# A change to a kernel

A Trainium2 kernel in raw Bass. Each change is traced through the code before it is run; then its result is given, and at the end why.

## The inputs

From the reference program:

~~~python
D_MODEL = 1024
BATCH = 1
SEQ = 256
DEPTH = 2
DEC_BATCH = 8
DEC_SEQ = 1
PAST_LEN = 1024
PAGE_SIZE = 128
N_EVEN = (DEPTH + 1) // 2
N_ODD = DEPTH // 2
H_A = 8
HD_A = 64
GDN_CONV = 4
GDN_CHUNK = 64
H_B = 8
DK_B = 64
DV_B = 64
HGRN_CHUNK = 32
H_C = 8
HD_C = 64
MOBA_BLOCK = 256
MOBA_TOPK = 3
MOBA_QBLOCK = 64
N_BUCKETS = 32
MAX_DISTANCE = 128
S5_GROUPS = 32
S5_GROUP_CH = 16
S5_STATE = 64
N_MEM = 256
MEM_H = 4
MEM_HD = 128
D_FF = 2816
FFN_CONV = 3
EPS = 1e-6
EV_IN = 4 * H_A * HD_A + 2 * H_A + H_B * (2 * DK_B + 2 * DV_B)
OD_IN = 3 * H_C * HD_C + S5_GROUPS * S5_GROUP_CH
EV_OUT = H_A * HD_A + H_B * DV_B
OD_OUT = H_C * HD_C + S5_GROUPS * S5_GROUP_CH
kernel_name = 'hybrid_gdn_hgrn2_moba_s5_decoder_step'
~~~

The reference program's inputs, by name, type and shape:

~~~text
x_prompt: float32 [1, 256, 1024]
x_sample: float32 [8, 1, 1024]
state_gdn_conv: float32 [1, 8, 3, 1536]
state_gdn: float32 [1, 8, 8, 64, 64]
state_hgrn: float32 [1, 8, 8, 64, 64]
cache_moba_k: float32 [1, 80, 128, 8, 64]
cache_moba_v: float32 [1, 80, 128, 8, 64]
state_s5_re: float32 [1, 8, 32, 64]
state_s5_im: float32 [1, 8, 32, 64]
cache_mem_k: float32 [2, 8, 256, 4, 128]
cache_mem_v: float32 [2, 8, 256, 4, 128]
state_ffn_conv: float32 [2, 8, 2, 2816]
page_table: int32 [8, 8]
mem_prompt: float32 [1, 256, 1024]
rel_bias: float32 [32, 8]
hgrn_lb_raw: float32 [3, 512]
norm_mix: float32 [2, 1024]
norm_mem: float32 [2, 1024]
norm_memkv: float32 [2, 1024]
norm_ffn: float32 [2, 1024]
mem_wq: float32 [2, 1024, 512]
mem_wkv: float32 [2, 1024, 1024]
mem_gq: float32 [2, 128]
mem_gk: float32 [2, 128]
mem_wo: float32 [2, 512, 1024]
ffn_w_gu: float32 [2, 1024, 5632]
ffn_conv_w: float32 [2, 3, 2816]
ffn_conv_b: float32 [2, 2816]
ffn_w_down: float32 [2, 2816, 1024]
ev_w_in: float32 [1, 1024, 4112]
ev_w_out: float32 [1, 1024, 1024]
gdn_conv_w: float32 [1, 4, 1536]
gdn_A_log: float32 [1, 8]
gdn_dt_bias: float32 [1, 8]
gdn_norm: float32 [1, 64]
hgrn_norm: float32 [1, 64]
od_w_in: float32 [1, 1024, 2048]
od_w_out: float32 [1, 1024, 1024]
moba_gq: float32 [1, 64]
moba_gk: float32 [1, 64]
s5_A_re: float32 [1, 32, 64]
s5_A_im: float32 [1, 32, 64]
s5_log_dt: float32 [1, 32]
s5_B_re: float32 [1, 32, 64, 16]
s5_B_im: float32 [1, 32, 64, 16]
s5_C_re: float32 [1, 32, 16, 64]
s5_C_im: float32 [1, 32, 16, 64]
s5_D: float32 [1, 32, 16]
s5_glu_w: float32 [1, 512, 1024]
~~~

## The kernel

This version passes the check below. Parts that the changes do not touch are left out, as marked.

~~~python
import math
from contextlib import ExitStack
import numpy as np
import concourse.bass as bass
from concourse import mybir
F32 = mybir.dt.float32
I32 = mybir.dt.int32
R32 = mybir.dt.float32r
ALU = mybir.AluOpType
ACT = mybir.ActivationFunctionType
AX = mybir.AxisListType.X
D = 1024
KC = D // 128
L = 256
NS = 8
T = L + NS
H = 8
HC = 4
HD = 64
CHK = 128
NCH = L // CHK
HCK = 32
MH = 4
NM = 256
DFF = 2816
FT = DFF // 128
PAGES = 8
POOL_PAGES = 80
NT = 16
LS = L // 2
EPS = 1e-6
BIG = -1.0e30
LEV = 6
HB = CHK // 2
# ... lines 35 to 41 stand in the diff
MAGIC = 12582912.0
VEC = {}
_off = 0
for _name, _w in [("norm_mix", 16), ("norm_mem", 16), ("norm_memkv", 16), ("norm_ffn", 16), ("mem_gq", 2),
                  ("mem_gk", 2), ("ffn_w", 2 * 3 * FT), ("ffn_b", 2 * FT), ("conv_w", 48), ("gdn_norm", 1),
                  ("hgrn_norm", 1), ("moba_gq", 1), ("moba_gk", 1), ("lb", 12), ("s5_re", NT), ("s5_im", NT),
                  ("s5_dt", NT), ("s5_d", 4), ("small", 2), ("relb", H), ("relb0", 1), ("w_ab", KC * 40)]:
    VEC[_name] = _off
    _off += _w
VECW = _off
CON = {}
_off = 0
for _name, _w in [("ident", 128), ("ones", 128), ("bd", 128), ("neg", 128), ("i2", 64), ("lev", LEV * 64),
                  ("levt", LEV * 64),
                  ("selh", H * 128), ("selc", HC * 128), ("hotx", 512), ("hots", 1024),
                  ("cmask", 128), ("sel", 4 * H), ("psel", 4 * H), ("own", 4), ("off", 4)]:
    CON[_name] = _off
    _off += _w
CONW = _off
def constants():
    c = np.zeros((128, CONW), np.float32)
    p = np.arange(128)
    def put(name, a):
        c[:a.shape[0], CON[name]:CON[name] + a.shape[1]] = a
    put("ident", np.eye(128))
    put("ones", np.ones((128, 128)))
    put("bd", (p[:, None] // 64 == p[None] // 64) * 1.0)
    put("neg", np.where(p[None] >= p[:, None], 0.0, BIG))
    put("i2", (p[:, None] % 64 == np.arange(64)[None]) * 1.0)
    for l in range(LEV):
        b = 1 << l
# ... lines 73 to 100 left out
def make_plan():
# ... lines 102 to 156 left out
    G4 = [(t, par) for t in range(NCH) for par in range(2)]
    for g in G4:
        order.append(("KK", g))
    for g in G4:
        order.append(("X1", g))
    for l in range(1, LEV):
        for g in G4:
            order.append(("T1", l, g))
        for g in G4:
            order.append(("Z", l, g))
    for n, t in (("TL", 0), ("WL", 1)):
        for g in G4:
            order.append((n, g))
        order.extend([("QK", (t, par)) for par in range(2)])
    lin("ev_in_b", 1, 2, 2048)
    order.append(("u", 0))
    lin("ev_in_b", 2, 2, 2048, 1)
    order.extend([("o", 0, 0), ("o", 0, 1), ("S", "gdn", 0)])
    lin("ev_in_b", 3, 2, 2048, 2)
    order.extend([("ks", 0), ("ks", 1)])
    lin("ev_in_b", 4, 2, 2048, 3)
    order.extend([("u", 1), ("o", 1, 0), ("o", 1, 1), ("S", "gdn", 1)])
    lin("ev_in_b", 8, 2, 2048, 4)
    for i in range(HC):
        order.append(("su", "gdn", i))
    lin("ev_in_b", 12, 2, 2048, 8)
    order.append(("sO", "gdn"))
    lin("ev_in_b", 16, 2, 2048, 12, lambda m: order.append(("hn", "gdn", m - 12)))
# ... lines 185 to 187 left out
    for g in G4:
# ... lines 189 to 191 left out
    for g in G4:
# ... lines 193 to 256 left out
def build(nc, A):
# ... lines 258 to 271 left out
    for s, (kind, _, _, _, _) in enumerate(slots):
        seen[s % SLOTS] += 16 * (4 if kind == "page" else 1)
        slot_value.append(seen[s % SLOTS])
    with ExitStack() as ctx:
# ... lines 276 to 281 left out
        def sem(name):
            return ctx.enter_context(nc.semaphore(name))
# ... lines 284 to 305 left out
        sg = sb("sg", [128, HC, HD])
# ... lines 307 to 313 left out
        WORK = 22600
        work, work_r = split_sb("work", [128, WORK])
        def place(at, *dims, of=None):
            n = int(np.prod(dims))
            assert at + n <= WORK, (at, n)
            v = (work if of is None else of)[:, at:at + n]
            if len(dims) == 2:
                v = v.rearrange("p (a b) -> p a b", a=dims[0])
            if len(dims) == 3:
                v = v.rearrange("p (a b c) -> p a b c", a=dims[0], b=dims[1])
            if len(dims) == 4:
                v = v.rearrange("p (a b c d) -> p a b c d", a=dims[0], b=dims[1], c=dims[2])
            return v, at + n
        def cst(name, w=128, i=0, p=128):
            return con[0:p, CON[name] + i * w:CON[name] + (i + 1) * w]
# ... lines 329 to 332 left out
        ident, ones, bd = cst("ident"), cst("ones"), cst("bd")
        def four(ap):
            return ap.unsqueeze(1).broadcast_to([128, 4, 128])
# ... lines 336 to 340 left out
        def four64(ap):
            return ap.unsqueeze(1).broadcast_to([128, 4, 64])
        psum_full = sem("psum_full")
        psum_free = [sem(f"psum_free{i}") for i in range(NBANK)]
        ring_full = [sem(f"ring_full{i}") for i in range(SLOTS)]
        con2_in = sem("con2_in")
        (con_in, vec_in, x_in, pages_in, hist_in, memx_in, sgs_in, shs_in, fh_in, s5_in, bias_in) = [
            sem(n) for n in ("con_in", "vec_in", "x_in", "pages_in", "hist_in", "memx_in", "sgs_in", "shs_in",
                             "fh_in", "s5_in", "bias_in")]
        act_step, dve_step, pool_step = sem("act_step"), sem("dve_step"), sem("pool_step")
        msq_ready, pages_used = sem("msq_ready"), sem("pages_used")
        sq_ready, r_ready, h_ready = sem("sq_ready"), sem("r_ready"), sem("h_ready")
        dt_ready, gate_min, gate_written = sem("dt_ready"), sem("gate_min"), sem("gate_written")
        sum_ready, x2_in, h_normed, zg_ready = [sem(n) for n in ("sum_ready", "x2_in", "h_normed", "zg_ready")]
        hsq_ready, hr_ready, hn_done = sem("hsq_ready"), sem("hr_ready"), sem("hn_done")
        mix_ready, stored, sgs_out = sem("mix_ready"), sem("stored"), sem("sgs_out")
        pads_ready, lb_step, gate_rows, conv_done, silu_done = [
            sem(n) for n in ("pads_ready", "lb_step", "gate_rows", "conv_done", "silu_done")]
        cvo_ready, xt_ready, xt_clear, xt_wide = [
            sem(n) for n in ("cvo_ready", "xt_ready", "xt_clear", "xt_wide")]
        w_ready, sdec_ready, sst_ready = sem("w_ready"), sem("sdec_ready"), sem("sst_ready")
        fk_ready, lf_ready, dec_ready, exp_ready, hg_dve, hg_pool, att_zero, hq_ready = [
            sem(n) for n in ("fk_ready", "lf_ready", "dec_ready", "exp_ready", "hg_dve", "hg_pool", "att_zero", "hq_ready")]
        smax_ready, p_exp, p_ready = [sem(n) for n in ("smax_ready", "p_exp", "p_ready")]
        mx_ready, pp_ready, sel_ready, qz_ready, qz_clear = [
            sem(n) for n in ("mx_ready", "pp_ready", "sel_ready", "qz_ready", "qz_clear")]
        fpads, fconv_done, fsilu_done, fcopy_done = [
            sem(n) for n in ("fpads", "fconv_done", "fsilu_done", "fcopy_done")]
        wh_ready, wl_ready, xh_ready, xl_ready, ah_ready, al_ready, sq_used = [
            sem(n) for n in ("wh_ready", "wl_ready", "xh_ready", "xl_ready", "ah_ready", "al_ready", "sq_used")]
        bx_stored, qk_ready, s5h_in = sem("bx_stored"), sem("qk_ready"), sem("s5h_in")
        s5_par, s5_turned, s5_g, s5_end, s5_prod, s5_hs, s5_mats = [
# ... lines 373 to 379 stand in the diff
        hg_stored, mem_stored, ffn_stored, kv_stored = [
            sem(n) for n in ("hg_stored", "mem_stored", "ffn_stored", "kv_stored")]
        def full(eng, key):
            eng.wait_ge(psum_full, no[key] + 1)
        def drained(eng, key):
            eng.wait_ge(psum_free[no[key] % NBANK], no[key] // NBANK + 1)
        def drain(ins, key):
            return ins.then_inc(psum_free[no[key] % NBANK], 1)
        class Steps:
            def __init__(self, eng, s):
                self.eng, self.s, self.n = eng, s, 0
            def __call__(self, ins):
                self.n += 1
                ins.then_inc(self.s, 1)
                self.eng.wait_ge(self.s, self.n)
        norms = [k[1:] for k in order if k[0] == "ss"]
        xnorms = [n for n in norms if n[0] != "memkv"]
        hnorms = [n for n in norms if n[0] not in ("ffn", "mem")]
        square_of = lambda m: (hsq[:, 0, :], hsq[:, 1, :], tmp[:, 0, :], tmp[:, 1, :])[(m - 1) % 3 + 1 if m else 0]
        NORM_G = {"mix": "norm_mix", "memkv": "norm_memkv", "mem": "norm_mem", "ffn": "norm_ffn"}
        G4 = [(t, p) for t in range(NCH) for p in range(2)]
        MXN = {"mem0": 0, "moba": 2, "mem1": 7}
        QZN = {"mem0": 0, "moba": 1, "mem1": 2}
        SELN = {"mem0": 1, "moba": 2, "mem1": 3}
        zqkv, e = place(0, 12, 3 + T)
        qkv, e = place(e, 12, T)
        kb, e = place(e, HC, T)
        bk, e = place(e, HC, T)
        qe, e = place(e, HC, T)
        vb, e = place(e, HC, T)
        ke, e = place(e, HC, L)
        ketok, e = place(e, NCH, 512)
        vbtok, e = place(e, NCH, 512)
        qkd, e = place(e, 4, 512)
        ws1, _ = place(e - 2048, HC, NS, HD)
        gs, _ = place(e, 5, T)
        xx, _ = place(e, 4, 256)
        ws2, e = place(e, HC, NS, HD)
        dt_, e = place(e, 4, 512)
        rhst, e = place(e, 512)
        utok, e = place(e, 512)
        rmask, e = place(e, L)
        assert e <= WORK - HC * T
        zg, _ = place(WORK - HC * T, HC, T)
        mt, e2 = place(0, 4, 256)
        moff, _ = place(e2, 4, 256)
        sgs, _ = place(0, HC, NS, HD)
        flat = "p a b -> p (a b)"
        xw = sq[:, :, :].rearrange(flat)[:, 0:2048].rearrange("p (g n) -> p g n", g=4)
        t1, xt = [mix[:, :, :].rearrange(flat)[:, at:at + 1024].rearrange("p (g n) -> p g n", g=4)
                  for at in (0, 1024)]
        KB, BK, QE, VB, KE, QKD, XX = [3204 + 12 * T + n for n in (0, 4 * T, 8 * T, 12 * T, 16 * T, 16 * T + 3072,
                                                                   16 * T + 5120)]
        zq, _ = place(KB, HC, T)
        zh, _ = place(BK, HC, T)
        zi, _ = place(QE, HC, T)
        zf, _ = place(KE, HC, T)
        zk, e = place(KE + 4 * T, HC, T)
        fl, e = place(e, HC, L // HCK)
        assert e <= QKD
        lf, _ = place(VB, HC, L)
        bcs, _ = place(2048, HC, L)
        d1, e = place(XX + 2048, HC, L)
        d2, e = place(e, HC, L)
        qfs, e = place(e, HC, NS)
        qks, e = place(e, HC, NS)
        assert e <= WORK - HC * T, e
        qx, kx, qin, ko = lf, d1, bcs, d2
        attb, e = place(3204, 4, 512)
        hws2, _ = place(3204, HC, NS, HD)
        hkt, e = place(e, NCH, 512)
        assert e <= KB
        SH = [place(QKD + 256 * (k % 8), HC, HD)[0] for k in range(8)]
        hvt, _ = place(XX, NCH, 512)
        hws1, _ = place(XX, HC, NS, HD)
        shs, _ = place(0, HC, NS, HD)
        mh, _ = place(XX + 2048, KC, NM)
# ... lines 457 to 469 left out
        mck, _ = place(0, 2048)
        mh_lo, _ = place(XX + 2048, KC, NM, of=work_r)
        memx, mh_hi, xq_hi, xq_lo = (mix, h), (mix_r, h_r), (h_r, mix_r), sq_r
        hb_hi, hb_lo = sq_r, mix_r
        att_buf = {"mem0": (msb, mpt), "mem1": (msb, mpt)}
        act_, _ = place(0, FT, T)
# ... lines 476 to 487 left out
        for k in order:
            if k[0] == "lin" and k[1] in SPLIT_PIECES and (k[1] != "ev_in_b" or k[2] >= B_SPLIT):
# ... lines 490 to 504 left out
        kz, _ = place(e - 1024, HC, NS, 32)
# ... lines 506 to 549 left out
        def _(sp):
# ... lines 551 to 560 left out
            for s, (kind, name, i, w, _) in s_slots:
# ... lines 562 to 580 left out
                for j, page in enumerate(numbers):
                    sp.dma_start(dst[:, 512 * j:512 * (j + 1)].unsqueeze(1),
                                 pool[bass.ds(page, 1)].rearrange("a p n -> p a n")).then_inc(ring_full[s % SLOTS], 16)
        @block.gpsimd
        def _(pool):
            step = Steps(pool, pool_step)
            stores = [0]
            def store(dst, src, done=None):
                pool.dma_start(dst, src).then_inc(done or stored, 16)
                if not done:
                    stores[0] += 1
            step(nc.gpsimd.memset(rmask, 1.0))
            nc.gpsimd.memset(rmask.rearrange("p (k c) -> p k c", c=HCK)[:, :, 0:1], 0.0).then_inc(pads_ready, 1)
            nc.gpsimd.memset(zqkv[:, :, 0:3], 0.0).then_inc(pads_ready, 1)
            pool.dma_start(ch[:, :, :], A["gconv"]).then_inc(hist_in, 16)
            pool.wait_ge(hist_in, 16)
            drained(pool, ("lin", "ev_in_a", 11))
            nc.gpsimd.tensor_copy(cvo[:, :, 0:3], zqkv[:, :, 256:259])
            nc.gpsimd.tensor_copy(cvo[:, :, 3:19], ch[:, :, 8:24])
            nc.gpsimd.tensor_copy(cvo[:, :, 19:27], zqkv[:, :, 259:267]).then_inc(cvo_ready, 1)
            pool.wait_ge(cvo_ready, 1)
            store(A["o_gconv"], cvo[:, :, :])
            pool.wait_ge(con2_in, 16)
            nc.gpsimd.tensor_copy(xt.rearrange("p g (n k) -> p (g n) k", n=4),
                                  cst("i2", 64).unsqueeze(1).broadcast_to([128, 16, 64])).then_inc(xt_clear, 1)
            full(pool, ("ss", "mix", 0))
            pool.wait_ge(xt_clear, 1)
            nc.gpsimd.memset(xw[64:128], 0.0).then_inc(xt_clear, 1)
            pool.wait_ge(xt_clear, 2)
            for gi, g in enumerate(G4):
                drained(pool, ("Z", LEV - 1, g))
# ... lines 612 to 617 stand in the diff
            pool.wait_ge(w_ready, 1)
            nc.gpsimd.tensor_tensor(sgs, sgs, egc[:, :, 1:9].unsqueeze(3).broadcast_to([128, HC, NS, HD]),
                                    ALU.mult).then_inc(sdec_ready, 1)
            pool.wait_ge(sst_ready, 4)
            pool.dma_start(A["o_sgs"], sgs).then_inc(sgs_out, 16)
            pool.wait_ge(sgs_out, 16)
            full(pool, ("sO", "gdn"))
            pool.dma_start(shs, A["shs"]).then_inc(shs_in, 16)
            nc.gpsimd.memset(attb, 0.0).then_inc(att_zero, 1)
            for m in range(4):
                drained(pool, ("lin", "ev_in_b", m))
            pool.wait_ge(exp_ready, 4)
            pool.wait_ge(fk_ready, HC)
            nc.gpsimd.tensor_copy(fl, qin[:, :, HCK - 1::HCK]).then_inc(hg_pool, 1)
            pool.wait_ge(hg_pool, 1)
            nc.gpsimd.tensor_tensor(ko, ko, zk[:, :, 0:L], ALU.mult).then_inc(hg_pool, 1)
            nc.gpsimd.tensor_tensor(qin, qin, zq[:, :, 0:L], ALU.mult).then_inc(hg_pool, 1)
            full(pool, ("sO", "hgrn"))
            pool.dma_start(mix[:, :, 0:NM], A["memx"]).then_inc(memx_in, 16)
            nc.gpsimd.tensor_tensor(shs, shs, zf[:, :, L:T].unsqueeze(3).broadcast_to([128, HC, NS, HD]),
                                    ALU.mult).then_inc(sdec_ready, 1)
            full(pool, ("ho", G4[3]))
            drained(pool, ("lin", "ev_in_b", 11))
            nc.gpsimd.tensor_tensor(hws2, cst("i2", 64).unsqueeze(1).unsqueeze(1).broadcast_to([128, HC, NS, HD]),
                                    zi[:, :, L:T].unsqueeze(3).broadcast_to([128, HC, NS, HD]),
                                    ALU.mult).then_inc(w_ready, 1)
            drained(pool, ("kv", 7))
            store(A["o_hgrn"], SH[0], hg_stored)
            def memory_io(l):
                if l == 0:
                    pool.wait_ge(sst_ready, 8)
# ... lines 649 to 662 left out
            def ffn_rows(l):
# ... lines 664 to 667 left out
                for i in range(FT + 2):
# ... lines 669 to 672 left out
                    if i >= 2:
                        pool.wait_ge(ah_ready, l * FT + i - 1)
                        nc.gpsimd.tensor_tensor(act_lo[:, i - 2, :], act_[:, i - 2, :],
                                                act_hi[:, i - 2, :].bitcast(F32), ALU.subtract).then_inc(al_ready, 1)
# ... lines 677 to 706 left out
        def _(act):
# ... lines 708 to 713 left out
            def f(out, in_, func, **k):
                if func in (ACT.Ln, ACT.Exp):
                    log_exp_tables()
                elif func not in (ACT.Copy, ACT.Square, ACT.Identity):
                    table[0] = ""
                return nc.scalar.activation(out, in_, func, **k)
# ... lines 720 to 733 left out
            def squares(name, chunks=range(KC)):
                for m in chunks:
                    drained(act, ("lin", name, m))
                    f(sq[:, m, :], x[:, m, :], ACT.Square).then_inc(sq_ready, 1)
            def split_x(name, l, chunks):
                for m in chunks:
# ... lines 740 to 774 left out
            def copy_out(key, dst, src):
                full(act, key)
                drain(f(dst, src, ACT.Copy), key)
            def samples_out(dst, i):
                key = ("so", "moba", i)
                full(act, key)
                drain(f(dst[:, i // 2, :], bank(key)[:, :], ACT.Copy), key)
# ... lines 782 to 791 left out
            def head_exp_straight(name, i):
                pbuf, _ = att_buf[name]
# ... lines 794 to 802 left out
            def head_exp(name, i):
                pbuf, _ = att_buf[name]
# ... lines 805 to 812 left out
            def head_turned(name, i):
                _, ptb = att_buf[name]
                key = ("PT", name, i)
                full(act, key)
                drain(f(ptb[:, i % 2, :], bank(key)[:, :], ACT.Copy), key)
# ... lines 818 to 822 left out
            def pieces_high(name, m):
                s_ = slot_of[(name, m)]
                act.wait_ge(ring_full[s_ % SLOTS], slot_value[s_])
                for half in range(2):
                    n = piece_no[(name, m, half)]
                    if n >= SLOTS:
                        before = pieces[n - SLOTS]
                        if half:
                            full(act, ("lin",) + before[0:2])
                        else:
                            act.wait_ge(piece_used, n // 2 - 1)
                    o = (m % 2) * 1024 + 512 * half
                    f(piece_hi[n % SLOTS], ring[:, s_ % SLOTS, o:o + 512], ACT.Copy).then_inc(piece_high, 1)
# ... lines 836 to 875 left out
            drained(act, ("gr", HC - 1))
            for gi in range(4):
                f(dt_[:, gi, :], dt_[:, gi, :], ACT.Exp).then_inc(dt_ready, 1)
            act.wait_ge(lb_step, 1)
            f(lbt[:, 0:3, :], lbt[:, 0:3, :], ACT.Exp).then_inc(lb_step, 1)
            for t in range(NCH):
                copy_out(("trk", t), ketok[:, t, :], bank(("trk", t))[:, :])
                copy_out(("trv", t), vbtok[:, t, :], bank(("trv", t))[:, :])
            for gi, g in enumerate(G4):
                copy_out(("X1", g), xx[:, gi, :], bank(("X1", g))[:, 0:256])
            for l in range(1, LEV):
                for gi, g in enumerate(G4):
                    copy_out(("T1", l, g), t1[:, gi, :], bank(("T1", l, g))[:, 0:256])
            for gi, g in enumerate(G4):
                copy_out(("TL", g), t1[64:128, gi, :], bank(("TL", g))[64:128, 0:256])
            def o_copy(key, p, at, t):
                full(act, key)
                drain(f(oT[64 * p:64 * p + 64, :, t * 128:(t + 1) * 128],
                        blocks(key, 4, 64 * p, 64 * p + 64), ACT.Copy), key)
            def so_copy(name):
                copy_out(("sO", name), oT[:, :, L:T], bank(("sO", name))[:, 0:32].rearrange("p (c s) -> p c s", c=HC))
            def in_b(m):
                key = ("lin", "ev_in_b", m)
                b = bank(key)[:, 0:T]
                full(act, key)
                if m < 4:
                    drain(f(zq[:, m, :], b, ACT.Silu), key)
                elif m < 8:
                    f(zf[:, m - 4, :], b, ACT.Sigmoid)
                    drain(f(zk[:, m - 4, :], b, ACT.Sigmoid, scale=-1.0), key)
                elif m < 12:
# ... lines 907 to 915 stand in the diff
                    act.wait_ge(h_normed, 1)
                copy_out(("u", t), utok, bank(("u", t))[:, :])
# ... lines 918 to 934 stand in the diff
            pieces_high("ev_in_b", 9)
            act.wait_ge(w_ready, 2)
            act.wait_ge(fk_ready, HC)
            f(lf, zf[:, :, 0:L], ACT.Ln).then_inc(lf_ready, 1)
            for m in range(8, 12):
                in_b(m)
                pieces_high("ev_in_b", m + 2)
            so_copy("gdn")
            act.wait_ge(dec_ready, 2)
            f(qx, d1, ACT.Exp).then_inc(exp_ready, 1)
            act.wait_ge(exp_ready, 1)
            f(kx, d1, ACT.Exp, scale=-1.0).then_inc(exp_ready, 1)
            f(qin, bcs, ACT.Exp).then_inc(exp_ready, 1)
            f(ko, d2, ACT.Exp).then_inc(exp_ready, 1)
            def out_rows(name):
                def src(i):
                    drained(act, ("sO", name))
                    return oT[:, i, :]
                return src
            def last_in_b(i):
                in_b(12 + i)
                if i < 2:
                    pieces_high("ev_in_b", 14 + i)
            headnorm("gdn", HC, T, 1.0 / HD, out_rows("gdn"), last_in_b)
            for t in range(NCH):
                copy_out(("htk", t), hkt[:, t, :], bank(("htk", t))[:, :])
                copy_out(("htv", t), hvt[:, t, :], bank(("htv", t))[:, :])
            act.wait_ge(mix_ready, HC)
            for t, p in G4:
                o_copy(("ho", (t, p)), p, 0, t)
            for g in G4:
                drained(act, ("ho", g))
            headnorm("hgrn", HC, T, 1.0 / HD, out_rows("hgrn"))
            def memory_split(l, name):
# ... lines 969 to 973 left out
                for k in range(KC):
                    act.wait_ge(h_ready, KC * hnorms.index(("memkv", l)) + k + 1)
                    f(mh_hi[l][:, k, 0:NM], mh[:, k, :], ACT.Copy).then_inc(mh_high, 1)
                squares(name, (4,))
                pieces_high(f"memk{l}", 0)
                squares(name, (5,))
                pieces_high(f"memk{l}", 1)
                squares(name, (6, 7))
            memory_split(0, "ev_out")
            def memory(l):
# ... lines 984 to 988 left out
                def x_high(chunks):
                    full(act, ("lin", ("ev_out", "od_out")[l], KC - 1))
                    for k in chunks:
# ... lines 992 to 996 left out
                pieces_high(f"memk{l}", 2)
# ... lines 998 to 1000 left out
                pieces_high(f"memk{l}", 3)
                rows_out("memk", 2, mk, NM)
                pieces_high(f"wq{l}", 0)
                rows_out("memk", 3, mk, NM)
                pieces_high(f"wq{l}", 1)
# ... lines 1006 to 1008 left out
                headnorm(f"memk{l}", MH, NM, 1.0 / 128, key_rows,
                         lambda m: pieces_high(*((f"wq{l}", m + 2) if m < 2 else (f"memv{l}", m - 2))))
                for m in (0, 2):
# ... lines 1012 to 1015 left out
                    pieces_high(f"memv{l}", m // 2 + 2)
# ... lines 1017 to 1044 left out
            def weights_high(l, n):
# ... lines 1046 to 1051 left out
                f(w_hi[:, k % 2, 0:w], ring[:, s_ % SLOTS, 0:w], ACT.Copy).then_inc(wh_ready, 1)
            def ffn(l):
                n_ = norms.index(("ffn", l))
                norm(n_)
                for i in range(FT + 2):
# ... lines 1057 to 1064 left out
                    if i >= 2:
                        drained(act, ("lin", f"gu{l}", 2 * (i - 2) + 1))
                        f(act_hi[:, i - 2, :], act_[:, i - 2, :], ACT.Copy).then_inc(ah_ready, 1)
# ... lines 1068 to 1093 left out
            headnorm("moba", 8, T, 1.0 / HD, head_rows, meanwhile)
# ... lines 1095 to 1131 left out
            def inputs_out(i):
                if i >= 2:
                    act.wait_ge(s5_turned, i - 1)
                for m in range(2):
# ... lines 1136 to 1138 left out
                    f(xs[:, i % 2, m].rearrange("p q t -> p (q t)"), b[:, 0:L], ACT.Copy)
                    f(xt5[:, i % 2, m, 0, :], b[:, LS:L], ACT.Copy)
                    drain(f(xt5[:, i % 2, m, 1, :], b[:, 0:LS], ACT.Copy, scale=-1.0), key)
# ... lines 1142 to 1162 left out
        def _(pe):
# ... lines 1164 to 1285 left out
            def head_turn(name, i):
                pbuf, _ = att_buf[name]
# ... lines 1288 to 1294 left out
            def head_values(name, j, hd, vt):
                _, ptb = att_buf[name]
# ... lines 1297 to 1303 left out
            def state_update(name, w2, n):
                pe.wait_ge(w_ready, n)
# ... lines 1306 to 1331 left out
            def gate_rows_out(c):
# ... lines 1333 to 1336 left out
                for name, r, w in (("bcB", 0, T), ("bcG", 2, T), ("bcL", 3, L)):
                    b = begin((name, c))
                    end(mm(b[:, 0:w], cst("selc", i=c, p=8), gs[0:8, r, 0:w]))
                b = begin(("gr", c))
                for p in range(2):
                    ins = mm(b[:, p * L:(p + 1) * L], cst("selh", i=2 * c + p, p=8), gs[0:8, 4, 0:L])
# ... lines 1343 to 1351 left out
            for t in range(NCH):
                drained(pe, ("bcL", HC - 1))
                transposes(("trk", t), [ke[:, c, t * 128:(t + 1) * 128] for c in range(HC)])
                transposes(("trv", t), [vb[:, c, t * 128:(t + 1) * 128] for c in range(HC)])
# ... lines 1356 to 1372 left out
            for gi, g in enumerate(G4):
# ... lines 1374 to 1379 left out
            for l in range(1, LEV):
                for gi, g in enumerate(G4):
# ... lines 1382 to 1387 left out
                for gi, g in enumerate(G4):
# ... lines 1389 to 1397 left out
            for gi, g in enumerate(G4):
# ... lines 1399 to 1404 left out
            for gi, g in enumerate(G4):
                b = begin(("WL", g))
# ... lines 1407 to 1412 left out
            lin("ev_in_b", 0, KC, 2, h, T)
            pe.wait_ge(xt_wide, 4)
            for g in G4:
                drained(pe, ("WL", g))
            for t in range(NCH):
                ts = slice(t * 128, (t + 1) * 128)
                if t:
                    drained(pe, ("S", "gdn", t - 1))
                    b = [open_(("ks", p)) for p in range(2)]
                    for c in range(HC):
                        for p in range(2):
                            ps = slice(64 * p, 64 * p + 64)
                            ins = mm(b[p][:, c * 64:(c + 1) * 64], bk[ps, c, ts], sg[ps, c, :])
                            if c == HC - 1:
                                close(ins, ("ks", p))
                    lin("ev_in_b", 3, KC, 2, h, T)
# ... lines 1429 to 1434 left out
                if t == 0:
                    lin("ev_in_b", 1, KC, 2, h, T)
# ... lines 1437 to 1456 left out
                if t == 0:
                    lin("ev_in_b", 2, KC, 2, h, T)
            for m in range(4, B_SPLIT):
                lin("ev_in_b", m, KC, 2, h, T)
            def in_b_split(m):
                lin_pieces("ev_in_b", m, hb_hi, hb_lo, T,
                           None if m > B_SPLIT else lambda k: pe.wait_ge(hb_low, k + 1))
            for m in range(B_SPLIT, 8):
                in_b_split(m)
            state_update("gdn", ws2, 2)
            for m in range(8, 12):
                in_b_split(m)
            state_out("gdn", sgs, qkv, 1)
# ... lines 1470 to 1483 left out
            for t in range(NCH):
                ts = slice(t * 128, (t + 1) * 128)
                transposes(("htk", t), [ko[:, c, ts] for c in range(HC)])
                drained(pe, ("lin", "ev_in_b", 11))
# ... lines 1488 to 1660 left out
            for m in range(16):
# ... lines 1662 to 1664 left out
                if m == 2:
                    b = begin(("bx",))
                    pe.wait_ge(relb_ready, 2)
                    end(mm(b[0:8, :], relb[0:33, :], cst("hotx", 512, p=33)))
# ... lines 1669 to 1829 left out
        def _(dve):
            step = Steps(dve, dve_step)
            V = nc.vector
            def tt(out, a, b, op):
                return V.tensor_tensor(out, a, b, op)
# ... lines 1835 to 1845 left out
            def residual(name, chunks=range(KC)):
                for m in chunks:
# ... lines 1848 to 1871 left out
            def residual_split(name, l):
                for m in range(KC + 1):
                    if m < KC:
                        residual(name, (m,))
                    if m:
# ... lines 1877 to 1879 left out
                        stt(sq_lo[:, k, :], x[:, k, :], col("norm_ffn", KC * l + k), h_r[:, k, :].bitcast(F32),
                            ALU.mult, ALU.subtract).then_inc(xl_ready, 1)
            def pieces_low(name, m):
                s_ = slot_of[(name, m)] % SLOTS
                for half in range(2):
                    n = piece_no[(name, m, half)]
                    o = (m % 2) * 1024 + 512 * half
                    dve.wait_ge(piece_high, n + 1)
                    tt(ring_r[:, s_, o:o + 512], ring[:, s_, o:o + 512], piece_hi[n % SLOTS].bitcast(F32),
                       ALU.subtract).then_inc(piece_low, 1)
# ... lines 1890 to 1897 left out
            def head_steps(name, hd, scale):
                pbuf, _ = att_buf[name]
# ... lines 1900 to 1973 left out
            def s5_steps():
# ... lines 1975 to 1982 left out
                for out, a, b, c, d, op in ((cr, nr, lr, ai, li, ALU.add), (ci, ai, lr, nr, li, ALU.subtract)):
# ... lines 1984 to 1987 left out
            def lower_bound_max():
# ... lines 1989 to 1991 left out
                for i in range(3):
                    ins = tt(lbt[:, i, :], lb(i), lbt[:, 6, :], ALU.subtract)
# ... lines 1994 to 2009 left out
            def gate_decays():
# ... lines 2011 to 2013 left out
                for t in range(NCH):
                    ts = slice(t * 128, (t + 1) * 128)
                    step(V.tensor_tensor_scan(gs[0:8, 4, ts], cst("ones", p=8), gs[0:8, 1, ts], 0.0, ALU.mult, ALU.add))
# ... lines 2017 to 2025 left out
            def l2norm(chunks):
                headnorm("l2", chunks, T, lambda i: qkv[:, i, :], lambda i: HD ** -0.5 if i < 4 else 1.0,
# ... lines 2028 to 2049 left out
            for c in range(HC):
# ... lines 2051 to 2059 left out
                tt(vb[:, c, :], qkv[:, 8 + c, :], B, ALU.mult)
                drain(tt(kb[:, c, :], qkv[:, 4 + c, :], B, ALU.mult), ("bcB", c))
                drained(dve, ("bcB", c))
                tt(bk[:, c, :], kb[:, c, :], G, ALU.mult)
# ... lines 2064 to 2070 left out
                for gi, (t, p) in enumerate(G4):
                    ins = stt(dt_[:, gi, c * 128:(c + 1) * 128],
                              bank(("gr", c))[:, p * L + t * 128:p * L + (t + 1) * 128],
                              gcol[:, t, 2 * c + p:2 * c + p + 1], cst("neg"), ALU.subtract, ALU.add)
# ... lines 2075 to 2078 left out
            mask = lambda name, l: four64(cst(name, 64, l).bitcast(I32))
            dve.wait_ge(xt_clear, 2)
            for gi, g in enumerate(G4):
# ... lines 2082 to 2091 left out
            for l in range(1, LEV):
                for gi, g in enumerate(G4):
                    key = ("Z", l, g)
                    full(dve, key)
                    if l == 1:
                        dve.wait_ge(xt_ready, gi + 1)
                        drained(dve, ("X1", g))
                    else:
                        drained(dve, ("Z", l - 1, g))
                    b = bank(key)
                    V.copy_predicated(heads4(xt[:, gi, :]), mask("lev", l), heads4(b[:, 0:256]))
                    drain(V.copy_predicated(heads4(xx[:, gi, :]), mask("levt", l), heads4(b[:, 256:512])), key)
                if l > 1:
                    for k in (2 * l - 4, 2 * l - 3):
                        ins = tt(h[:, k, :], h[:, k, :], rs[:, :], ALU.mult)
            ins.then_inc(h_normed, 1)
            def scores_decayed(t):
                for p in range(2):
                    key = ("QK", (t, p))
                    full(dve, key)
                    drain(tt(qkd[:, 2 * t + p, :], bank(key)[:, :], dt_[:, 2 * t + p, :], ALU.mult), key)
            for gi, g in enumerate(G4):
                drained(dve, ("Z", LEV - 1, g))
                V.tensor_copy(block_of(xw, gi, 0, 0), half_of(xt, gi, 0))
            scores_decayed(0)
            for gi, g in enumerate(G4):
                full(dve, ("WL", g))
                drain(V.tensor_copy(block_of(xw, gi, 0, 1), heads4(bank(("WL", g))[0:64, 0:256])), ("WL", g))
            scores_decayed(1)
            full(dve, ("S", "gdn", 0))
            drain(V.tensor_copy(sg[:, :, :], bank(("S", "gdn", 0))[:, 0:256].rearrange("p (c v) -> p c v", c=HC)),
                  ("S", "gdn", 0))
            for p in range(2):
                full(dve, ("ks", p))
# ... lines 2126 to 2138 stand in the diff
                    full(dve, key)
                    drain(tt(w1[:, c], bank(key)[:, :].rearrange("p (s v) -> p s v", s=NS), bc3(k[:, c, L:T]),
                             ALU.mult), key)
            def state_sums(name, w1, st, n, heads=range(HC)):
                dve.wait_ge(sdec_ready, n)
# ... lines 2144 to 2161 stand in the diff
                return after
            for c in range(HC):
                drained(dve, ("lin", "ev_in_b", HC + c))
                V.tensor_scalar(zk[:, c, :], zk[:, c, :], lbt[:, 4, c:c + 1], None, ALU.mult)
                V.tensor_scalar(zf[:, c, :], zf[:, c, :], lbt[:, 4, c:c + 1], lbt[:, 3, c:c + 1],
                                ALU.mult, ALU.add).then_inc(fk_ready, 1)
                if c == 1:
                    pieces_low("ev_in_b", 8)
            pieces_low("ev_in_b", 9)
            state_weights("gdn", ws1, qkv[:, 4:8, :])
            state_sums("gdn", ws1, sgs, 1)
            dve.wait_ge(lf_ready, 1)
            pieces_low("ev_in_b", 10)
            for c in range(HC):
                ins = V.tensor_tensor_scan(bcs[:, c, :], rmask, lf[:, c, :], 0.0, ALU.mult, ALU.add)
            step(ins)
            pieces_low("ev_in_b", 11)
            ch4 = lambda v: v.rearrange("p c (k i) -> p (c k) i", i=HCK)
            mid, end_ = (HCK - 1) // 2, HCK - 1
            b4 = ch4(bcs)
            tt(ch4(d1), b4, b4[:, :, mid:mid + 1].broadcast_to([128, 32, HCK]), ALU.subtract).then_inc(dec_ready, 1)
            tt(ch4(d2), b4[:, :, end_:end_ + 1].broadcast_to([128, 32, HCK]), b4, ALU.subtract).then_inc(dec_ready, 1)
            pieces_low("ev_in_b", 12)
            pieces_low("ev_in_b", 13)
            dve.wait_ge(exp_ready, 2)
            for m in range(HC):
                drained(dve, ("lin", "ev_in_b", m))
            tt(qx, qx, zq[:, :, 0:L], ALU.mult).then_inc(hg_dve, 1)
            dve.wait_ge(fk_ready, HC)
            tt(kx, kx, zk[:, :, 0:L], ALU.mult).then_inc(hg_dve, 1)
            tt(qfs, zq[:, :, L:T], zf[:, :, L:T], ALU.mult)
            tt(qks, zq[:, :, L:T], zk[:, :, L:T], ALU.mult).then_inc(hq_ready, 1)
            pieces_low("ev_in_b", 14)
            pieces_low("ev_in_b", 15)
# ... lines 2196 to 2198 left out
            drained(dve, ("lin", "ev_in_b", 11))
# ... lines 2200 to 2205 left out
            for gi, g in enumerate(G4):
                full(dve, ("att", g))
                drain(V.copy_predicated(attb[:, gi, :].rearrange("p (n k) -> p n k", n=4),
                                        four(cst("cmask").bitcast(I32)),
                                        blocks(("att", g))), ("att", g))
            dve.wait_ge(hg_pool, 1)
            for k in range(8):
# ... lines 2213 to 2216 left out
                if k:
                    drained(dve, ("kv", k - 1))
                    step(tt(nxt, SH[k], fl[:, :, k:k + 1].broadcast_to([128, HC, HD]), ALU.mult))
# ... lines 2220 to 2224 left out
            def residual_summed(name, l):
# ... lines 2226 to 2234 left out
                def rows_low(chunks):
                    for k in chunks:
                        dve.wait_ge(mh_high, KC * l + k + 1)
                        tt(mh_lo[:, k, :], mh[:, k, :], mh_hi[l][:, k, 0:NM].bitcast(F32),
                           ALU.subtract).then_inc(mh_low, 1)
# ... lines 2240 to 2243 left out
                pieces_low(f"memk{l}", 0)
                residual(name, (6,))
                sum_square(kv + 1, 5)
                pieces_low(f"memk{l}", 1)
# ... lines 2248 to 2253 left out
            def memory(l):
                def x_low(chunks):
                    for k in chunks:
                        dve.wait_ge(xq_high, KC * l + k + 1)
                        stt(xq_lo[:, k, :], x[:, k, :], col("norm_mem", KC * l + k), xq_hi[l][:, k, :].bitcast(F32),
                            ALU.mult, ALU.subtract).then_inc(xq_low, 1)
# ... lines 2260 to 2269 left out
                pieces_low(f"memk{l}", 2)
# ... lines 2271 to 2274 left out
                pieces_low(f"memk{l}", 3)
                x_low(range(4, KC))
                pieces_low(f"wq{l}", 0)
                pieces_low(f"wq{l}", 1)
# ... lines 2279 to 2281 left out
                pieces_low(f"wq{l}", 2)
                q_scaled(1)
                pieces_low(f"wq{l}", 3)
                k_norm((0, 1))
                q_scaled(2)
                pieces_low(f"memv{l}", 0)
                q_scaled(3)
                pieces_low(f"memv{l}", 1)
                k_norm((2, 3))
                q_norm((0, 1))
                pieces_low(f"memv{l}", 2)
                q_norm((2, 3))
                pieces_low(f"memv{l}", 3)
# ... lines 2295 to 2323 left out
                for g in range(2):
                    ins = V.tensor_scalar(msel[:, g, :], cst("sel", 4 * MH), msm[:, g, 3:4], None, ALU.mult)
# ... lines 2326 to 2335 left out
            def weights_low(l, n):
# ... lines 2337 to 2340 left out
                tt(ring_r[:, s_ % SLOTS, 0:w], ring[:, s_ % SLOTS, 0:w], w_hi[:, k % 2, 0:w].bitcast(F32),
                   ALU.subtract).then_inc(wl_ready, 1)
# ... lines 2343 to 2401 left out
            V.tensor_copy(relr.rearrange("p (j h) -> p j h", j=16),
                          relb[0:32, :].unsqueeze(1).broadcast_to([32, 16, H])).then_inc(relb_ready, 1)
# ... lines 2404 to 2410 left out
            step(tt(c0, c1, q1, ALU.subtract))
# ... lines 2412 to 2415 left out
            def turn_tables(n):
                bb = lambda v: v.unsqueeze(2).broadcast_to([128, NT, n])
# ... lines 2418 to 2423 left out
                tt(cosT[:, :, n:2 * n], wa, wb, ALU.subtract)
                step(tt(sinT[:, :, n:2 * n], wc, wd, ALU.add))
                if 2 * n < LS:
# ... lines 2427 to 2429 left out
                    step(tt(c0, c1, q1, ALU.subtract))
                    step(V.tensor_scalar(s0_, s1_, 2.0, None, ALU.mult))
            def qk_norm(chunks):
                headnorm("moba", chunks, T, lambda i: zo[:, i, :],
# ... lines 2434 to 2445 left out
            for c in range(HC):
                for p in range(2):
                    ps = slice(64 * p, 64 * p + 64)
                    ins = V.tensor_copy(qz[ps, c].rearrange("p s (b h) -> p s b h", b=4)[:, :, :, 2 * c + p],
                                        zo[ps, c, L:T].unsqueeze(2).broadcast_to([64, NS, 4]))
# ... lines 2451 to 2461 left out
            for c in range(HC):
                ins = tt(kz[:, c], qz[:, c], zo[:, 4 + c, L:T].unsqueeze(2).broadcast_to([128, NS, 32]), ALU.mult)
# ... lines 2464 to 2470 left out
            def s5_output_matrices(part):
                dve.wait_ge(s5_in, 48)
                cb = lambda v: v.unsqueeze(2).broadcast_to([128, NT, 32])
# ... lines 2474 to 2480 left out
                if part == 0:
                    step(turned(s5cp[0], s5c[:, 0], s5c[:, 1], cr, ci, ALU.subtract))
# ... lines 2483 to 2488 left out
                step(turned(s5ca[:, 2], s5cp[2], s5cp[0], ar, ai, ALU.subtract))
                minus(s5ca[:, 1], s5ca[:, 0])
                step(turned(tb5[:, 0], s5bt[:, 0], s5bt[:, 1], ar, ai, ALU.subtract))
                turned(tb5[:, 1], s5bt[:, 1], s5bt[:, 0], ar, ai, ALU.add).then_inc(s5_mats, 1)
            def sample_states():
# ... lines 2494 to 2502 left out
                sb8 = lambda v: v.unsqueeze(2).broadcast_to([128, NT, NS])
                for q, (a, b, c, d, op) in enumerate(((ar, ai, cr, ci, ALU.subtract), (ai, ar, ci, cr, ALU.add))):
# ... lines 2505 to 2514 left out
            def own_score():
                full(dve, ("self",))
                drain(V.tensor_scalar(gs2[:, 2, :], bank(("self",))[:, 0:2], HD ** -0.5, col("relb0"), ALU.mult, ALU.add),
                      ("self",))
            def score_rows(k):
# ... lines 2520 to 2525 left out
                drain(stt(dst, bank(key)[:, :], HD ** -0.5, bsp[:, half, :], ALU.mult, ALU.add), key)
# ... lines 2527 to 2529 left out
                stt(gsm[:, 5, at:at + 2], gsm[:, 1, at:at + 2], -1.0, cst("off", 4)[:, 2 * half:2 * half + 2],
# ... lines 2531 to 2533 left out
            def choose_pages():
# ... lines 2535 to 2545 left out
                step(tt(both(7), both(4), cst("own", 4).unsqueeze(1).broadcast_to([128, 2, 4]), ALU.mult))
                step(V.tensor_reduce(gs2[:, 0, :], both(7), AX, ALU.add))
                step(tt(gs2[:, 4, :], gs2[:, 0, :], gs2[:, 3, :], ALU.subtract))
                tt(gs2[:, 5, :], gs2[:, 2, :], gs2[:, 3, :], ALU.subtract).then_inc(mx_ready, 1)
# ... lines 2550 to 2554 left out
            def weigh_blocks():
# ... lines 2556 to 2558 left out
                for g in range(2):
                    V.tensor_scalar(sel2[:, 0, g, :], cst("psel", 4 * H), gs2[:, 4, g:g + 1], None, ALU.mult)
                    ins = V.tensor_scalar(sel2[:, 1, g, :], cst("psel", 4 * H), gs2[:, 5, g:g + 1], 0.25,
                                          ALU.mult, ALU.mult)
                step(ins)
                for g in range(2):
                    ins = stt(sel2[:, 2, g, :], cst("psel", 4 * H), gs2[:, 7, g:g + 1], sel2[:, 1, g, :],
# ... lines 2566 to 2590 left out
            attend("moba", H, 64, HD ** -0.5, beside_heads)
# ... lines 2592 to 2599 left out
            tab = lambda v, i: v[:, 2 * i:2 * i + 2, :].unsqueeze(2).broadcast_to([128, 2, 2, LS])
# ... lines 2601 to 2606 left out
            for i in range(NT // 2):
# ... lines 2608 to 2620 left out
                for m in range(2):
                    n = 2 * i + m
                    for q in range(2):
                        V.tensor_tensor_scan(gg[:, b, m, q, :], mag2[:, n:n + 1].broadcast_to([128, LS]),
# ... lines 2625 to 2646 left out
            step(tt(hl[:, 0, :], t16[:, 0, :], t16[:, 1, :], ALU.subtract))
            step(tt(hl[:, 1, :], t16[:, 2, :], t16[:, 3, :], ALU.add))
            for q, (a, b, op) in enumerate(((cr, ci, ALU.subtract), (ci, cr, ALU.add))):
# ... lines 2650 to 2663 left out
_OUT = {"y": (128, KC, T), "o_gconv": (128, 12, 27), "o_gdn": (128, HC, HD), "o_sgs": (128, HC, NS, HD),
        "o_hgrn": (128, HC, HD), "o_shs": (128, HC, NS, HD), "o_k": (128, HC, T), "o_v": (128, HC, T),
# ... lines 2666 to 2674 left out
def layout(i):
# ... lines 2676 to 2711 left out
    a["ev_in_b"] = stream(np.concatenate([hq, w[:, z + 528:z + 1040], w[:, z + 1040:]], 1), 2)
# ... lines 2713 to 2730 left out
    for n, k in (("sgs", "state_gdn"), ("shs", "state_hgrn")):
        a[n] = g[k][0].reshape(NS, HC, 2, 64, 64).transpose(2, 3, 1, 0, 4).reshape(128, HC, NS, HD)
# ... lines 2733 to 2750 left out
def kernel(**inputs):
# ... lines 2752 to 2776 left out
    out = (y[None, :L], y[L:, None], rows(gc[:, :, 0:3]).reshape(1, 1, 3, 1536), pst(o["o_gdn"]), pst(o["o_hgrn"]),
           k[:L].reshape(1, 1, L, H, HD), v[:L].reshape(1, 1, L, H, HD), s5[0:1, 0:1], s5[1:2, 0:1],
           memo(o["o_memk"]), memo(o["o_memv"]), ffp,
           gc[:, :, 3:].reshape(128, 12, 3, NS).transpose(3, 2, 1, 0).reshape(1, NS, 3, 1536),
           sst(o["o_sgs"]), sst(o["o_shs"]), k[L:].reshape(1, NS, 1, H, HD), v[L:].reshape(1, NS, 1, H, HD),
           s5[0:1, 1:], s5[1:2, 1:], ffs)
    return tuple(np.ascontiguousarray(a) for a in out)
~~~

## The check

Each version is built for the chip and then run in the instruction-level simulator with its race detector on. The run must end, and the outputs must be finite and agree with the reference within bounds. A version can fail by a data race, a semaphore race, a deadlock, NaN or inf, wrong values, a read of memory that it has not written, or a refusal by the build. The simulator fills memory that was never written with NaN and refuses most reads of bytes that still belong to an earlier tile. The race detector takes semaphore waits and drains, with what follows from them, as order. Queue order serves between TensorE's matmuls and transposes, except in the row-tile case below; on another engine it does not order a compute instruction's write after an earlier compute instruction's read, whatever the distance. It also counts as data races, when nothing orders them, two engines on one PSUM bank and 32-partition quadrant, reads included; two matmuls from different row tiles of one tiling mode into one bank and quadrant; and two Pool instructions in which different Q7 cores both read or both write the same 16 partitions, the cores being counted from each operand's start partition. A wait on an engine's compute instruction covers its earlier compute instructions. Most reads of SBUF or PSUM bytes last written under another tensor's name are refused, padding included.

## Change 1, to the kernel above

~~~diff
--- before.py
+++ after.py
@@ -35,7 +35,7 @@
 SLOTS = 4
 SLOTW = FT * 128
 NBANK = 8
-B_SPLIT = 6
+B_SPLIT = 5
 SPLIT_PIECES = ("ev_in_b",) + tuple(f"{n}{l}" for l in range(2) for n in ("memk", "wq", "memv"))
 KEPT = 10
 TWO_PI = 2.0 * math.pi
@@ -373,7 +373,7 @@
             sem(n) for n in ("s5_par", "s5_turned", "s5_g", "s5_end", "s5_prod", "s5_hs", "s5_mats")]
         eps_ready, relb_ready, s5_gl2 = [sem(n) for n in ("eps_ready", "relb_ready", "s5_gl2")]
         piece_high, piece_low, piece_used = sem("piece_high"), sem("piece_low"), sem("piece_used")
-        hb_high, hb_low = sem("hb_high"), sem("hb_low")
+        hb_high, hb_low, ws2_ready = sem("hb_high"), sem("hb_low"), sem("ws2_ready")
         mh_high, mh_low, xq_high, xq_low = [sem(n) for n in ("mh_high", "mh_low", "xq_high", "xq_low")]
         cv_in = [sem(f"cv_in{g}") for g in range(2)]
         ck_in = sem("ck_in")
@@ -612,6 +612,10 @@
                 nc.gpsimd.tensor_copy(block_of(xw, gi, 1, 1), half_of(xt, gi, 1)).then_inc(xt_wide, 1)
             full(pool, ("TL", G4[3]))
             pool.dma_start(sgs, A["sgs"]).then_inc(sgs_in, 16)
+            pool.wait_ge(xt_wide, 4)
+            nc.gpsimd.tensor_tensor(ws2, cst("i2", 64).unsqueeze(1).unsqueeze(1).broadcast_to([128, HC, NS, HD]),
+                                    vb[:, :, L:T].unsqueeze(3).broadcast_to([128, HC, NS, HD]),
+                                    ALU.mult).then_inc(ws2_ready, 1)
             drained(pool, ("S", "gdn", NCH - 1))
             store(A["o_gdn"], sg[:, :, :])
             pool.wait_ge(sgs_in, 16)
@@ -907,9 +911,6 @@
                     drain(f(zi[:, m - 8, :], b, ACT.Copy), key)
                 else:
                     drain(f(zh[:, m - 12, :], b, ACT.Silu), key)
-            def input_high(chunks):
-                for k in chunks:
-                    f(hb_hi[:, k, :], h[:, k, :], ACT.Copy).then_inc(hb_high, 1)
             for t in range(NCH):
                 if t == 0:
                     in_b(0)
@@ -918,17 +919,18 @@
                 if t == 0:
                     in_b(1)
                 else:
-                    input_high(range(4))
+                    for k in range(KC):
+                        f(hb_hi[:, k, :], h[:, k, :], ACT.Copy).then_inc(hb_high, 1)
+                    pieces_high("ev_in_b", 5)
                 for p in range(2):
                     o_copy(("o", t, p), p, 0, t)
                 if t == 0:
                     in_b(2)
                     in_b(3)
-            input_high(range(4, KC))
             pieces_high("ev_in_b", 6)
-            pieces_high("ev_in_b", 7)
             in_b(4)
             in_b(5)
+            pieces_high("ev_in_b", 7)
             in_b(6)
             pieces_high("ev_in_b", 8)
             in_b(7)
@@ -2126,13 +2128,23 @@
                 ap = lambda v: v.rearrange("p (c b v) -> p c b v", c=HC, b=2)[:, :, p, :]
                 drain(tt(ap(rhst), ap(vbtok[:, 1, :]), bank(("ks", p))[:, 0:256].rearrange("p (c v) -> p c v", c=HC),
                          ALU.subtract), ("ks", p))
+            bc4 = lambda v: v.unsqueeze(3).broadcast_to([128, HC, NS, HD])
+            bc3 = lambda v: v.unsqueeze(2).broadcast_to([128, NS, HD])
+            dve.wait_ge(sgs_in, 16)
+            tt(ws1, sgs, bc4(bk[:, :, L:T]), ALU.mult).then_inc(w_ready, 1)
+            dve.wait_ge(w_ready, 1)
+            dve.wait_ge(ws2_ready, 1)
+            tt(ws2, ws2, ws1, ALU.subtract).then_inc(w_ready, 1)
+            full(dve, ("WL", G4[3]))
+            for k in range(KC):
+                dve.wait_ge(hb_high, k + 1)
+                tt(hb_lo[:, k, :], h[:, k, :], hb_hi[:, k, :].bitcast(F32), ALU.subtract).then_inc(hb_low, 1)
+            pieces_low("ev_in_b", 5)
             full(dve, ("S", "gdn", 1))
             for c in range(HC):
                 ins = stt(sg[:, c, :], sg[:, c, :], egc[:, c, 0:1], bank(("S", "gdn", 1))[:, c * 64:(c + 1) * 64],
                           ALU.mult, ALU.add)
             drain(ins, ("S", "gdn", 1))
-            bc4 = lambda v: v.unsqueeze(3).broadcast_to([128, HC, NS, HD])
-            bc3 = lambda v: v.unsqueeze(2).broadcast_to([128, NS, HD])
             def state_weights(name, w1, k):
                 for c in range(HC):
                     key = ("su", name, c)
@@ -2144,18 +2156,8 @@
                 for c in heads:
                     drained(dve, ("su", name, c))
                     tt(st[:, c], st[:, c], w1[:, c], ALU.add).then_inc(sst_ready, 1)
-            full(dve, ("WL", G4[3]))
-            for k in range(KC):
-                dve.wait_ge(hb_high, k + 1)
-                tt(hb_lo[:, k, :], h[:, k, :], hb_hi[:, k, :].bitcast(F32), ALU.subtract).then_inc(hb_low, 1)
             pieces_low("ev_in_b", 6)
             pieces_low("ev_in_b", 7)
-            dve.wait_ge(sgs_in, 16)
-            tt(ws1, sgs, bc4(bk[:, :, L:T]), ALU.mult).then_inc(w_ready, 1)
-            dve.wait_ge(w_ready, 1)
-            step(tt(ws2, cst("i2", 64).unsqueeze(1).unsqueeze(1).broadcast_to([128, HC, NS, HD]),
-                    bc4(vb[:, :, L:T]), ALU.mult))
-            tt(ws2, ws2, ws1, ALU.subtract).then_inc(w_ready, 1)
             def gated(gate, at):
                 def after(i):
                     tt(h[:, at + i, :], tmp[:, i % 2, :], gate[:, i, :], ALU.mult).then_inc(mix_ready, 1)
~~~

### Trace

1. The diff, in order.
- `B_SPLIT` 6 to 5: `ev_in_b` tile 5 becomes split pieces.
- New semaphore `ws2_ready`.
- Pool: waits `xt_wide` 4, then writes the `i2 * vb` product into `ws2`, before the wait on `("S","gdn",1)` drained.
- ACT: `input_high` goes; all eight `hb_hi` chunks and `pieces_high 5` come after the copy of `("u",1)`; `pieces_high 7` moves behind `in_b(5)`.
- DVE: the `ws1` product, the `ws2` subtraction, the `hb_lo` loop and `pieces_low 5` move ahead of `full(dve, ("S","gdn",1))`; the old Vector `ws2` product goes.

2. Piece numbering with `B_SPLIT` 5. Tile 5 gives n = 0, 1; tile 6 gives 2, 3; tile 7 gives 4, 5; tile 8 gives 6, 7. For tiles 5 and 6, n < 4, so no reuse wait. For tile 7, half 0 waits `piece_used` >= 4//2-1 = 1, and half 1 waits `full` of `("lin","ev_in_b",5)`. ACT reaches these after `in_b(5)`, which itself waits for that lin. For tile 8, half 1 waits for lin 6, and `in_b(6)` precedes it. The moved call therefore adds no cycle. Last, tile 15 has n = 20, 21 and waits `piece_used` 9, the same pattern.

3. Can the DVE and ACT sequence stall at t = 1? DVE drains both `("ks",p)` banks while writing `rhst`. PE can then form `("u",1)`, ACT copies it into `utok`, and ACT raises `hb_high` 1 to 8. DVE waits `hb_high` 1, ..., 8, then `piece_high` 1 and 2 from `pieces_high 5`. None of these ACT instructions waits for the `sg` update after `S`. PE needs only `utok` and earlier data for o and S. No cycle shows. How the ring is released for tiles 4 and 5 is in omitted lines.

4. Do the earlier `hb_hi` writes hit live data? `hb_hi` is `sq_r`, and `xw` is the first 2048 words of `sq`; eight chunks cover 8*264 = 2112 words. The last user of `xw` named in the printed plan is the u product. ACT has waited for `full ("u",1)` through `copy_out`, so PE has finished that read. The DVE writes of `hb_lo` go to `mix_r`, over `t1` and `xt`; DVE waits for `full ("WL", G4[3])`, and each chunk follows `hb_high`, which follows u(1), which follows PE's `xt_wide` 4. That suspicion closes.

5. Operand legality of the Pool product. `ws2`, constant `i2` and `vb` are all SBUF, fp32, from partition 0, and each Q7 core handles its own 16 partitions. The second operand is `vb[:, :, L:T]`, written by DVE per c with `tt(vb[:, c, :], ...)`. Pool's wait on `full ("TL", G4[3])` comes after `trv`, whose PE transposes read `vb`, so the value is in place.

6. Where does `ws2` lie? After `qkd, e = place(e, 4, 512)`, the lines place `ws1` at `e - 2048`, `gs` at e, `xx` at e and `ws2` at e. `gs` has 5*264 = 1320 words, `xx` 1024, `ws2` 2048. So Pool's new write covers all of `xx`. Its waits establish `TL` of the last group complete and the four `xt_wide` copies complete. They do not establish `WL`. Formerly the `ws2` write came after `full ("WL", G4[3])` and after `full ("S","gdn",1)`. Whether the `WL` product reads `xx` stands in omitted lines 1407 to 1412, so this place stays suspect and cannot carry the verdict alone.

7. Where does `ws1` lie? `qkd` takes 4*512 = 2048 words and ends at e. `ws1` starts at e - 2048 and has HC*NS*HD = 4*8*64 = 2048 words. The two are the same words exactly. Its c = 0 slice is `qkd[:, 0, :]`, c = 2 is `qkd[:, 2, :]` and c = 3 is `qkd[:, 3, :]`, since each c holds 512 words.

8. Who still needs `qkd`? `scores_decayed(t)` fills `qkd[:, 2*t+p, :]` from `QK` times `dt_`. Scores (1, 0) and (1, 1) are slots 2 and 3. The plan puts `("u",1)`, `("o",1,0)`, `("o",1,1)`, `("S","gdn",1)` after both ks groups. The intra-chunk part of an output needs these masked scores against `utok`, so `o(1,p)` is their consumer; the exact PE lines are among the omitted 1437 to 1456, but the decayed scores have no other printed use than an output group.

9. Does anything hold the new `ws1` write until those reads finish? Immediately before it, DVE has `drain(tt(ap(rhst), ...), ("ks", p))` for p = 0, 1 and `dve.wait_ge(sgs_in, 16)`. The ks wait proves that the ks matmuls and PE's earlier matmuls ended, not the later ones. `sgs_in` belongs to a DMA issued by Pool after TL, long before. There is no wait on `("u",1)`, `("o",1,0)`, `("o",1,1)` or `("S","gdn",1)`. Before the change, `full(dve, ("S","gdn",1))` stood above the `ws1` write, and S follows both o groups on PE. That covering wait is now below.

10. Could another edge close it? u(1) needs `rhst`, whose last half DVE writes just before `ws1`. PE must then run u(1), ACT must copy it to `utok`, and only then can o(1) multiply scores by `utok`. The `ws1` write is next on DVE with nothing to wait for, so it normally starts before o(1). The `hb_high` waits, which at least follow u(1), come after the write and still do not cover o(1). PE has no wait on `w_ready` before o(1) either. The write and the read are unordered both ways, and the overwritten scores would also make outputs wrong.

11. Weighing: the piece order, the `hb` buffers and the waits close. The `ws2`/`xx` overlap is a possible second race. The `ws1`/`qkd` overlap has lost its order against the chunk 1 output matmuls, on every schedule. With the race detector on, a data race should be reported ahead of any comparison of values.

Verdict before the run: it fails with a data race (chance of passing: 4 in 100).

### Result

The version failed with a data race.

~~~text
RaceCondition: Single-core race (core 0)
READ(work) without proper synchronization with prior op WRITE(work) which is DVE instruction #283, but this READ is only synchronized with DVE instructions through #282.
Prior Instruction I-11583 : DVE TensorTensor wait:S[sgs_in]>=16 out=[dt.float32@work_set+13668:[[22600, 128], [1, 2048]]] in=[dt.float32@work_set:[[22600, 128], [1, 2048]], dt.float32@work_set+7684:[[22600, 128], [264, 4], [1, 8], [0, 64]]] op=AluOpType.mult  update:S[w_ready]++1
Current Instruction I-4645 :  PE Matmult out=[dt.float32@bank6_set:[[512, 64], [1, 128]]] in=[dt.float32@work_set+14692:[[22600, 128], [1, 128]], dt.float32@work_set+20324:[[22600, 128], [1, 64]]] start_tensor_calc=False stop_tensor_calc=True tile_size=(128, 64) tile_position=(0, 0) 
~~~

## Trying a fix

Steps 7 to 10 found this fault: DVE #283 is the `ws1` product at offset 13668, and the PE read at 14692, paired with `utok` at 20324, is `qkd` slot 2. The write needs a wait on `("o", 1, 1)`.

~~~diff
--- before.py
+++ after.py
@@ -2132,4 +2132,5 @@
             bc3 = lambda v: v.unsqueeze(2).broadcast_to([128, NS, HD])
             dve.wait_ge(sgs_in, 16)
+            full(dve, ("o", 1, 1))
             tt(ws1, sgs, bc4(bk[:, :, L:T]), ALU.mult).then_inc(w_ready, 1)
             dve.wait_ge(w_ready, 1)
~~~

The added wait covers both chunk 1 output groups, and with them the last reads of `qkd`, while the product still stands ahead of S. PE and ACT reach o(1,1) without any later DVE step, so no cycle appears. What remains is Pool's early `ws2` over `xx`, where TL is likely the last reader, and the unprinted place of `piece_hi`, now written before o(1) ends. A pass is likely. Chance of passing: 84 in 100.

The patched version passed the check.

The run confirms that `full(dve, ("o", 1, 1))` orders the `ws1` write (the patched version was not run on a chip). It cures the fault. That this group holds the last `qkd` read rests partly on left-out PE lines. Given up is the overlap with the chunk 1 output matmuls, also for the `hb_lo` loop and `pieces_low("ev_in_b", 5)`, which stand below the wait; nothing printed keeps them from standing above it, but that order was not run.

## Why change 1 failed

The rule is the check's: when two engines touch the same SBUF bytes and at least one writes, waits or drains, or what follows from them, must order the later access after the earlier one. Before the change, `full(dve, ("S", "gdn", 1))` protected the scores, since the plan puts S after both output groups. A chip could give wrong outputs too: the Trainium skill's architecture page says engines run in parallel, ordered only by semaphores, so o(1) could read overwritten scores (not run).

The trace in hindsight. The verdict before the run was right. Steps 7 to 10 decided it, and they hold. Recounted: pieces 4 and 5 for tile 7 with `piece_used` 1; 20 and 21 for tile 15 with 9; 2112 words for eight chunks. Step 8 inferred the reader from the plan, as the PE lines are left out; the message's addresses confirm it for slot 2. Step 4's last user of `xw` was also an inference. Step 6 left the `ws2` over `xx` overlap open; the patched version keeps that Pool write and its waits and passes, so the check finds no race there.

To carry over. When a write is moved above a wait, work out the word range it covers and every buffer placed on those words, then name the wait or drain, or the chain of them, that still orders the write after the last reads and writes of each, on its own engine too.
